# A change to a kernel

A Trainium2 kernel in raw Bass. Each change is traced through the code before it is run; then its result is given, and at the end why.

## The inputs

From the reference program:

~~~python
D_MODEL = 1024
BATCH = 1
SEQ = 256
DEPTH = 1
HEAD_DIM = 64
A_HEADS = 4
B_HEADS = 4
C_HEADS = 8
C_KV_HEADS = 2
A_W = A_HEADS * HEAD_DIM
B_W = B_HEADS * HEAD_DIM
C_QW = C_HEADS * HEAD_DIM
C_KVW = C_KV_HEADS * HEAD_DIM
N_BRANCH = 3
IN_SIZES = (A_W, A_W, A_W, B_W, B_W, B_W, B_HEADS, C_QW, C_KVW, C_KVW, D_MODEL, D_MODEL, D_MODEL)
IN_COLS = sum(IN_SIZES)
MOBA_BLOCK = 256
MOBA_TOPK = 3
Q_BLOCK = 128
WINDOW = 128
NUM_BUCKETS = 32
MAX_DISTANCE = 4096
D_FF = 2816
CONV_WIDTH = 3
EPS = 1e-6
NEG = -1e30
SCALE = HEAD_DIM ** -0.5
MEM_LEN = 256
D_MIX = D_MODEL
D_RWKV = D_MIX // 2
D_CONV = D_MIX - D_RWKV
RWKV_HEAD = 64
RWKV_HEADS = D_RWKV // RWKV_HEAD
CONV_WIDTH_2 = 31
DECAY_LORA = 64
AAA_LORA = 64
MV_LORA = 32
GATE_LORA = 128
XA_HEADS = 4
XA_HEAD_DIM = D_MODEL // XA_HEADS
D_FF_2 = -(-8 * D_MODEL // (3 * 256)) * 256
RMS_EPS = 1e-6
LN_EPS = 1e-5
GN_EPS = 64e-5
DECAY_SCALE = math.exp(-0.5)
N_RWKV_COLS = 3 * D_RWKV + DECAY_LORA + AAA_LORA + GATE_LORA
def setup_inputs(seed=0):
    out = dict(first_inputs(seed))
    for name, value in second_inputs(seed + 1).items():
        if name != "x":
            out[name + "_2"] = value
    return out
def setup_inputs(seed=0):
    import zlib
    import numpy as np
    out = dict(_drawn_inputs(seed))
    spreads = {}
    factors = {'sinks': 3.041, 'conv_b': 2.691, 'conv_ln_b_2': 4.463, 'k_k_2': 7.708, 'lnx_b_2': 5.841}
    for name, (base, spread) in spreads.items():
        noise = np.random.default_rng([zlib.crc32(name.encode()), seed]).standard_normal(out[name].shape)
        drawn = base * np.exp(spread * noise) if base else spread * noise
        out[name] = __import__('jax').numpy.asarray(drawn.astype(out[name].dtype))
    for name, factor in factors.items():
        out[name] = (out[name] * factor).astype(out[name].dtype)
    return out
~~~

## The kernel

This version passes the check below. Parts that the changes do not touch are left out, as marked.

~~~python
import itertools
import math
from contextlib import ExitStack
import numpy as np
import concourse.bass as bass
from concourse import mybir
F32 = mybir.dt.float32
F32R = mybir.dt.float32r
ALU = mybir.AluOpType
ACT = mybir.ActivationFunctionType
AX = mybir.AxisListType
P = 128
T = 256
TT = T // P
D = 1024
KD = D // P
HD = 64
# ... lines 18 to 25 left out
CHUNK = 64
# ... lines 27 to 30 left out
RAW = 4
# ... lines 32 to 39 left out
FIRST_SLAB, _n = {}, 0
# ... lines 41 to 47 left out
FIRST_UNIT, _n = {}, 0
# ... lines 49 to 52 left out
for _name, _count in STAGE_UNITS:
    for _i in range(_count):
# ... lines 55 to 60 left out
        if _slab is None:
# ... lines 62 to 68 left out
VEC, _n = {}, 0
for _name, _count in VEC_PARTS:
    VEC[_name] = _n
    _n += _count
# ... lines 73 to 79 stand in the diff
STAT_AT = {_key: _i + 1 for _i, _key in enumerate(STAT_ORDER)}
ACCS = {"w_o": 0, "down": 1, "out2": 2, "wo2": 3, "down2": 4}
X_READY = {"w_o": 0, "down": 2, "ln_f": 4, "y1": 6, "y3": 8, "y5": 10}
LEVELS = 6
# ... lines 84 to 90 stand in the diff
MASKS, _n = {}, 0
# ... lines 92 to 98 stand in the diff
    MASKS[_name] = (_n, _count)
    _n += _count
LATE_COLS = _n - LATE_AT
MASK_WIDTH = max(MASK_COLS, LATE_AT + LATE_COLS)
# ... lines 103 to 109 left out
MEM_DONE, _n = {}, 0
for _name, _count in MEM_FILL:
    _n += _count
    MEM_DONE[_name] = sum(_n >= _end for _end in MEM_ENDS)
# ... lines 114 to 116 left out
def mem_place(i):
    stage, j = ("mem_a", i) if i < MEM_A else ("mem_b", i - MEM_A) if i < MEM_A + MEM_B else ("mem_c", i - MEM_A - MEM_B)
    return FIRST_SLAB[stage] + j, FIRST_UNIT[stage] + j + (stage == "mem_b" and j >= 2)
ACC_END = {name: FIRST_SLAB[name] + dict(STAGE_SLABS)[name] for name in ACCS}
# ... lines 121 to 127 stand in the diff
    "sumsq_ready", "rms_ready", "xn_ready", "xt_ready", "hT_hi_ready", "hT_lo_ready", "x_ready",
    "dve_step",
    "fb_split", "bias_ps_ready", "bias_row_ready", "fb_ready", "z_ready", "e_ready",
    "log1p_ready", "cum_row_ready", "cum_row_out", "cum_in", "cum_ready", "cum_tok_ready", "forget_ready", "scores_ready", "scores_freed",
# ... lines 132 to 149 left out
        self.engine, self.semaphore, self.count, self.turn, self.per_turn = engine, semaphore, 0, None, 0
# ... lines 151 to 158 left out
def build(nc, x_in, mem_in, weights, fb_w, pairs_vec, vec_in, rows_in, masks_in, late_in, onehot_in, table_in,
          row_small, lora_in, bias_scratch, out):
    with ExitStack() as ctx:
        def sb(name, shape, dt=F32, where=ctx):
            return where.enter_context(nc.sbuf_tensor(name, shape, dt))
        sems = {name: ctx.enter_context(nc.semaphore(name)) for name in SEMAPHORES}
        raw_in = [ctx.enter_context(nc.semaphore(f"raw_in_{s}")) for s in range(RAW)]
        out_freed = [sems["out_freed_0"], sems["out_freed_1"]]
        ps = ctx.enter_context(nc.psum_tensor("ps", [P, 8, 512], F32))
# ... lines 168 to 173 left out
        xn = sb("xn", [P, TT, D])
        shared = ExitStack()
        hT_hi = sb("hT_hi", [P, KD, T], F32R, shared)
        hT_lo = sb("hT_lo", [P, KD, T], F32R, shared)
# ... lines 178 to 184 stand in the diff
        vec = sb("vec", [P, VECS])
        omu = sb("omu", [P, 14])
        stat = sb("stat", [P, 64])
        fbw = sb("fbw", [P, KD * 4])
# ... lines 189 to 191 left out
        def m(name):
            at, width = MASKS[name]
            return masks[:, at:at + width]
# ... lines 195 to 218 left out
        norm_gain = sb("norm_gain", [P, D], F32, feed)
# ... lines 220 to 268 left out
        def bank(b):
            return ps[:, b, :]
        def banks(b, count):
            return ps[:, b:b + count, :].rearrange("p a n -> p (a n)")
        ident, ones_head, ones_all = m("ident"), m("ones_head"), m("ones_all")
        block = ctx.enter_context(nc.Block())
        @block.sync
        def _(sp):
# ... lines 277 to 289 left out
            for t in range(TT):
                for half in range(2):
                    cols = slice(half * 512, half * 512 + 512)
                    sp.wait_ge(sems["x_ready"], X_READY["y5"] + 2 * t + half + 1)
                    sp.dma_start(out[0, t * P:(t + 1) * P, cols], x[:, t, cols]).then_inc(sems["y_out"], 16)
            sp.wait_ge(sems["y_out"], 32 * TT)
        @block.gpsimd
        def _(pool):
            def load_norm_gain(name):
                n = 4 + NORM_GAINS.index(name)
                pool.dma_start(norm_gain[:, :], rows_in[n].partition_broadcast(P)).then_inc(sems["norm_gain_in"], 16)
            pool.wait_ge(sems["x_in_1"], 16)
            for src, dst in ((fb_w, fbw[:, :]), (onehot_in, onehot[:, :, :]), (table_in, table[:, :]),
                             (row_small.partition_broadcast(P), small[:, :])):
                pool.dma_start(dst, src).then_inc(sems["small_in"], 16)
            pool.dma_start(vec[:, :], vec_in).then_inc(sems["consts_in"], 16)
            pool.wait_ge(raw_in[0], 16)
            pool.dma_start(masks[:, MASKS_FIRST:MASK_COLS], masks_in[:, MASKS_FIRST:MASK_COLS])\
                .then_inc(sems["more_masks"], 16)
            def load_row_gain(n, free_after):
                if free_after:
                    pool.wait_ge(sems["x_ready"], free_after)
                pool.dma_start(row_gain[:, :], rows_in[n].partition_broadcast(P)).then_inc(sems["row_gain_in"], 16)
            pool.wait_ge(sems["bias_row_ready"], 2)
            pool.dma_start(bias_scratch[0:4, :], bias_row[0:4, 0, :]).then_inc(sems["bias_rows_out"], 16)
            pool.dma_start(bias_scratch[4:12, :], bias_row[0:8, 1, :]).then_inc(sems["bias_rows_out"], 16)
            pool.wait_ge(sems["bias_rows_out"], 32)
            for first, width in ((0, 2 * P), (2 * P, P)):
                src = bass.AP(bias_scratch.tensor, 0, [[1, P], [BIAS_ROW, 12], [1, width]])
                pool.dma_start(bias[:, :, first:first + width], src).then_inc(sems["bias_in"], 16)
# ... lines 320 to 328 left out
            pool.wait_ge(sems["xt_ready"], 4 * (TRANSPOSED.index("ln2") + 1))
            load_norm_gain("g0")
            for t in range(TT):
                pool.dma_start(xn[:, t, :], mem_in[0, t * P:(t + 1) * P, :]).then_inc(sems["mem_in"], 16)
            pool.dma_start(masks[:, LATE_AT:LATE_AT + LATE_COLS], late_in).then_inc(sems["late_in"], 16)
# ... lines 334 to 340 left out
            pool.wait_ge(sems["x_ready"], X_READY["ln_f"] + TT)
# ... lines 342 to 344 left out
            pool.wait_ge(sems["hT_lo_ready"], KD * FILL["mixed"] + 4)
            load_norm_gain("g2")
            load_row_gain(2, X_READY["y1"] + TT)
            pool.wait_ge(sems["xn_ready"], 2 * TT * (TRANSPOSED.index("g2") + 1))
            load_norm_gain("g4")
            load_row_gain(3, X_READY["y3"] + TT)
        @block.scalar
        def _(act):
# ... lines 353 to 360 stand in the diff
            def splits(last):
                while next_slab[0] <= min(last + AHEAD, SLABS - 1):
                    split(next_slab[0])
                    next_slab[0] += 1
            def sumsq(name, src, waits=None, between=None, tiles=range(TT)):
                q = STATS[name]
                for t in tiles:
                    if t and between:
                        between()
                    if waits:
                        waits(t)
# ... lines 372 to 375 left out
                    if name == "ln1":
                        act.wait_ge(sems["masks_ready"], 16)
                    act.wait_ge(sems["sumsq_ready"], STAT_AT[name, t])
                    A(stat[:, 4 * q + TT + t:4 * q + TT + t + 1], stat[:, 4 * q + t:4 * q + t + 1], ACT.Sqrt,
                      scale=1.0 / D, bias=m("eps")).then_inc(sems["rms_ready"], 1)
            def x_tile(name):
                return lambda t: act.wait_ge(sems["x_ready"], X_READY[name] + t + 1)
            def fill_memory():
                z, col = TRANSPOSED.index("mem"), VEC["mem_g"]
                for k in range(KD):
                    act.wait_ge(sems["xt_ready"], 4 * z + k // 2 + 1)
                    A(hTm_hi[:, k, :], ps[:, k // 2, k % 2 * T:k % 2 * T + T], ACT.Copy,
                      scale=vec[:, col + k:col + k + 1]).then_inc(sems["hT_hi_ready"], 1)
            def fill_part(name, t, half):
                act.wait_ge(sems["xt_ready"], 4 * TRANSPOSED.index(name) + 2 * t + half + 1)
                A(hT_hi[:, 4 * half:4 * half + 4, t * P:(t + 1) * P],
                  bank(transposed_half(t, half)).rearrange("p (k n) -> p k n", k=4), ACT.Copy)\
                    .then_inc(sems["hT_hi_ready"], 2)
# ... lines 394 to 397 left out
            def unit(u, turn=0):
                signal, count = UNIT_SIGNAL[u]
                act.wait_ge(sems[signal], count + 4 * turn)
                return bank(u % 2)
# ... lines 402 to 407 left out
            act.wait_ge(sems["stat_set"], 1)
            root_table(0)
            sumsq("ln1", lambda t: x[:, t, :], lambda t: act.wait_ge(sems[f"x_in_{t}"], 16))
            act.wait_ge(raw_in[0], 16)
# ... lines 412 to 419 stand in the diff
            A(fbw_hi[:, :], fbw[:, :], ACT.Copy).then_inc(sems["fb_hi"], 1)
            splits(2)
            act.wait_ge(sems["bias_ps_ready"], 1)
            A(bias_row[0:4, 0, :], ps[0:4, 6, 0:BIAS_ROW], ACT.Copy).then_inc(sems["bias_row_ready"], 1)
            A(bias_row[0:8, 1, :], ps[0:8, 7, 0:BIAS_ROW], ACT.Copy).then_inc(sems["bias_row_ready"], 1)
            n0, u0 = FIRST_SLAB["qkv"], FIRST_UNIT["qkv"]
            scale = HD ** -0.5
            qkv_parts = ((0, scale), (2, 1.0), ("v", 0), (4, scale), (6, 1.0), ("v", 256), ("kv", 512), (8, scale), (10, scale))
            def qkv_out(i):
                dst, s = qkv_parts[i]
                src = unit(u0 + i).rearrange("p (a n) -> p a n", a=2)
                if dst == "v":
                    evacuated(u0 + i, A(v_tok[:, :, s:s + T], src, ACT.Copy))
# ... lines 433 to 453 left out
            def outputs(g):
                for o in (2 * g, 2 * g + 1):
                    act.wait_ge(sems["pv_ready"], o + 1)
                    A(oT_hi[:, o, :], ps[:, 6 + o % 2, 0:T], ACT.Copy).then_inc(sems["oT_hi_ready"], 1)
# ... lines 458 to 464 left out
            act.wait_ge(sems["more_masks"], 16)
            A(forget[:, 1, :], forget[:, 1, :], ACT.Ln, bias=m("ones_all")[0:4, 0:1]).then_inc(sems["log1p_ready"], 1)
# ... lines 467 to 490 left out
            for k in range(KD):
                act.wait_ge(sems["merged_ready"], k // 2 + 1)
                A(hT_hi[:, k, :], mg[:, k, :], ACT.Copy).then_inc(sems["hT_hi_ready"], 1)
# ... lines 494 to 498 left out
                sumsq("ln2", lambda t: x[:, t, :], x_tile("w_o"), tiles=(t,))
                for half in range(2):
                    fill_part("ln2", t, half)
            def g_high(f, p, turn=0):
                act.wait_ge(sems["prod_ready"], PAIRS * f + p + 1 + 2 * turn)
                A(gT_hi[:, bass.ds(2 * p + 4 * turn, 2), :], ub[:, p % 2, 1, :, :],
                  ACT.Copy).then_inc(sems["g_hi_ready"], 1)
# ... lines 506 to 541 left out
            act.wait_ge(sems["mem_in"], 32)
# ... lines 543 to 554 left out
            sumsq("ln_f", lambda t: x[:, t, :], x_tile("down"), lambda: splits(n_a + 1))
            sumsq("g0", lambda t: x[:, t, :], x_tile("ln_f"))
# ... lines 557 to 567 left out
            def conv_out():
                act.wait_ge(sems["conv_mm"], 1)
                for i in range(4):
                    A(partial[:, i, :], bank(4 + i), ACT.Copy).then_inc(sems["conv_evac"], 1)
# ... lines 572 to 582 left out
            for i in range(11):
# ... lines 584 to 594 left out
                elif i == 4:
# ... lines 596 to 598 left out
                    A(rwide("g"), banks(6, 2), ACT.Copy).then_inc(sems["logw_ready"], 1)
# ... lines 600 to 606 left out
                elif i == 6:
                    act.wait_ge(sems["cum2_ready"], 1)
                    A(rwide("Pinv"), rwide("P"), ACT.Exp, scale=DECAY_SCALE).then_inc(sems["decay_ready"], 1)
                    A(rwide("Pprev"), rwide("Pprev"), ACT.Exp, scale=-DECAY_SCALE).then_inc(sems["decay_ready"], 1)
                    act.wait_ge(sems["decay_ready"], 1)
                    A(rwide("P"), rwide("P"), ACT.Exp, scale=-DECAY_SCALE).then_inc(sems["decay_ready"], 1)
                    act.wait_ge(sems["kkmax_ready"], 1)
                    A(rs[:, :], rs[:, :], ACT.Sqrt).then_inc(sems["kkrs_ready"], 1)
                elif i == 8:
                    conv_out()
                    act.wait_ge(sems["feat_ready"], 1)
                    for t in range(4):
                        A(rt("k", t), rt("k", t), ACT.Copy, scale=vec[:, VEC["r_k"] + t:VEC["r_k"] + t + 1])                            .then_inc(sems["k_weighted"], 1)
# ... lines 620 to 622 left out
            def to_token_rows(n, i, b):
                act.wait_ge(sems["tok_ready"], n)
                A(tok[:, i, :, :].rearrange("p a n -> p (a n)"), banks(b, 2), ACT.Copy).then_inc(sems["tok_evac"], 1)
# ... lines 626 to 646 left out
            A(rwide("Pinv"), banks(6, 2), ACT.Copy).then_inc(sems["mv_evac"], 1)
            for c in range(CHUNKS):
# ... lines 649 to 657 left out
                if c == 1:
# ... lines 659 to 663 left out
                    for t in range(4):
                        A(cacc[:, t, :], cacc[:, t, :], ACT.Silu, bias=vec[:, VEC["ln_b"] + t:VEC["ln_b"] + t + 1],
                          scale=vec[:, VEC["ln_g"] + t:VEC["ln_g"] + t + 1]).then_inc(sems["csilu_ready"], 1)
            act.wait_ge(sems["csilu_ready"], 4)
            act.wait_ge(sems["y_mm"], 1)
            for t in range(4):
                A(hT_hi[:, t, :], cacc[:, t, :], ACT.Copy).then_inc(sems["hT_hi_ready"], 1)
            act.wait_ge(sems["gc_ready"], 1)
            for half in range(2):
                A(rwide("tmp")[:, half * 512:half * 512 + 512], bank(2 + half), ACT.Square).then_inc(sems["gsq_ready"], 1)
# ... lines 674 to 680 left out
            for t in range(4):
                act.wait_ge(sems["y_final"], t // 2 + 1)
                A(hT_hi[:, 4 + t, :], rt("kk", t), ACT.Copy).then_inc(sems["hT_hi_ready"], 1)
# ... lines 684 to 687 left out
            sumsq("g2", lambda t: x[:, t, :], x_tile("y1"))
# ... lines 689 to 692 left out
            def queries(h):
                evacuated(u0 + h, A(q2T[:, 2 * h:2 * h + 2, :].rearrange("p a n -> p (a n)"), unit(u0 + h), ACT.Copy,
                                    scale=(D // 4) ** -0.5))
# ... lines 696 to 707 left out
            def cross_high(h):
                act.wait_ge(sems["xpv_ready"], h + 1)
                for j in range(2):
                    A(hT_hi[:, 2 * h + j, :], ps[:, CROSS_OUT[h], j * T:(j + 1) * T], ACT.Copy)\
                        .then_inc(sems["hT_hi_ready"], 1)
# ... lines 713 to 737 left out
                sumsq("g4", lambda t: x[:, t, :], x_tile("y3"), tiles=(t,))
# ... lines 739 to 757 left out
            def gu_high(p, turn=0):
# ... lines 759 to 765 left out
                A(gT_hi[:, bass.ds(2 * p + 4 * turn, 2), :], src, ACT.Copy).then_inc(sems["g_hi_ready"], 1)
# ... lines 767 to 777 left out
            A(tok[:, 1, 0, :], bank(6), ACT.Square, accum_out=stat[:, 40:41]).then_inc(sems["half_sum"], 1)
            act.wait_ge(sems["slab_used"], ACC_END["down2"])
            col = 4 * STATS["y5"] + 1
            A(tok[:, 1, 1, :], bank(7), ACT.Square, accum_out=stat[:, col:col + 1]).then_inc(sems["sumsq_ready"], 1)
# ... lines 782 to 786 left out
        def _(dve):
# ... lines 788 to 790 left out
            def split(n, turn=0):
                dve.wait_ge(sems["hi_ready"], n + 1 + SLABS_PER_TURN * turn)
                V.tensor_tensor(w_lo[:, n % RAW, :], raw[:, n % RAW, :], w_hi[:, n % RAW, :].bitcast(F32),
                                ALU.subtract).then_inc(sems["lo_ready"], 1)
# ... lines 795 to 802 left out
            def unit(u, turn=0):
                signal, count = UNIT_SIGNAL[u]
                dve.wait_ge(sems[signal], count + 4 * turn)
                return bank(u % 2)
# ... lines 807 to 810 left out
            def inverse_rms(name, t):
                q = STATS[name]
                rms = stat[:, 4 * q + TT + t:4 * q + TT + t + 1]
                dve.wait_ge(sems["rms_ready"], STAT_AT[name, t])
                do(V.reciprocal(rms, rms))
                settle()
                return rms
# ... lines 818 to 832 stand in the diff
                ks, cols = slice(4 * half, 4 * half + 4), slice(t * P, (t + 1) * P)
                V.tensor_tensor(hT_lo[:, ks, cols], bank(transposed_half(t, half)).rearrange("p (k n) -> p k n", k=4),
                                hT_hi[:, ks, cols].bitcast(F32), ALU.subtract).then_inc(sems["hT_lo_ready"], 2)
            def fill_normed(name):
                for t in range(TT):
                    for half in range(2):
                        fill_part(name, t, half, 2 * t + half)
            def normed_memory():
                for t in range(TT):
                    V.tensor_scalar(xn[:, t, :], xn[:, t, :], inverse_rms("mem", t), None, ALU.mult)\
                        .then_inc(sems["xn_ready"], 2)
            def fill_memory():
                z, col = FILL["mem"], VEC["mem_g"]
                for k in range(KD):
                    if k % 2 == 0:
                        dve.wait_ge(sems["hT_hi_ready"], KD * z + k + 2)
                    V.scalar_tensor_tensor(out=hTm_lo[:, k, :], in0=ps[:, k // 2, k % 2 * T:k % 2 * T + T],
                                           scalar=vec[:, col + k:col + k + 1], in1=hTm_hi[:, k, :].bitcast(F32),
                                           op0=ALU.mult, op1=ALU.subtract).then_inc(sems["hT_lo_ready"], 1)
            def fill_low(fill, k, src):
                dve.wait_ge(sems["hT_hi_ready"], KD * fill + k + 1)
# ... lines 854 to 868 stand in the diff
            dve.wait_ge(sems["more_masks"], 16)
            do(V.tensor_scalar(omu[:, :], vec[:, VEC["mu"]:VEC["mu"] + 14], -1.0, 1.0, ALU.mult, ALU.add))
            dve.wait_ge(sems["fb_hi"], 1)
            V.tensor_tensor(fbw_lo[:, :], fbw[:, :], fbw_hi[:, :].bitcast(F32), ALU.subtract)\
# ... lines 873 to 892 left out
            def maxima(g):
# ... lines 894 to 900 left out
                if kind == "C":
                    at = 4 * (g - 2)
# ... lines 903 to 928 left out
            dve.wait_ge(sems["bias_in"], 32)
# ... lines 930 to 935 left out
            V.tensor_tensor_scan(out=forget[:, 3, :], data0=m("ones_all")[0:4, 0:1].broadcast_to([4, T]), data1=forget[:, 2, :],
                                 initial=0.0, op0=ALU.mult, op1=ALU.add).then_inc(sems["cum_row_ready"], 1)
# ... lines 938 to 1009 left out
            def add_acc(name, tiles=range(TT)):
                for t in tiles:
# ... lines 1012 to 1015 left out
                    V.tensor_tensor(x[:, t, :], x[:, t, :], banks(4 + 2 * t, 2), ALU.add).then_inc(sems["x_ready"], 1)
# ... lines 1017 to 1085 left out
            dve.wait_ge(sems["row_gain_in"], 16)
# ... lines 1087 to 1089 left out
                V.scalar_tensor_tensor(out=x[:, t, :], in0=x[:, t, :], scalar=inverse_rms("ln_f", t),
                                       in1=row_gain[:, :], op0=ALU.mult, op1=ALU.mult).then_inc(sems["x_ready"], 1)
# ... lines 1092 to 1145 left out
                        do(V.tensor_tensor_scan(out=rt("P", t), data0=m("scan"), data1=rt("w", t), initial=0.0,
                                                op0=ALU.mult, op1=ALU.add))
# ... lines 1148 to 1165 left out
                    do(V.tensor_copy(pc[:, :, :], r4("P")[:, :, CHUNK - 1:T:CHUNK]))
# ... lines 1167 to 1202 left out
            for level in range(1, LEVELS):
# ... lines 1204 to 1224 left out
                for q in range(2):
                    us = slice(8 * q, 8 * q + 8)
                    if level < LEVELS - 1:
                        dve.wait_ge(sems["t_mm"], 2 * level + q - 1)
                        dve.wait_ge(sems["t_ready"], 2 * level + q - 1)
                        V.tensor_tensor(T_st[:, us, :], T_st[:, us, :], half_bank(4 + q),
                                        ALU.subtract).then_inc(sems["t_ready"], 1)
                for q in range(2):
# ... lines 1233 to 1235 left out
                    V.tensor_tensor(tt_st[:, us, :], tt_st[:, us, :], half_bank(6 + q),
                                    ALU.subtract).then_inc(sems["tt_ready"], 1)
# ... lines 1238 to 1293 left out
            V.tensor_tensor(rwide("w"), rwide("w"), banks(6, 2), ALU.add).then_inc(sems["ysum_ready"], 1)
# ... lines 1295 to 1319 left out
            def add_normed(name, gain, between=None, parts=1, tiles=range(TT)):
                dve.wait_ge(sems["row_gain_in"], 16 * (gain + 1))
                for t in tiles:
# ... lines 1323 to 1326 left out
                    inverse = inverse_rms(name, t)
                    for part in range(parts):
                        cols = slice(part * D // parts, (part + 1) * D // parts)
# ... lines 1330 to 1345 left out
            def cross_low(h):
                dve.wait_ge(sems["hT_hi_ready"], KD * FILL["xa"] + 2 * h + 2)
# ... lines 1348 to 1405 left out
            for half in range(2):
                if half:
                    dve.wait_ge(sems["sumsq_ready"], STAT_AT["y5", 1])
                cols = slice(half * 512, half * 512 + 512)
                do(V.tensor_tensor(xn[:, 1, cols], bank(6 + half), row_gain[:, cols], ALU.mult))
            inverse = inverse_rms("y5", 1)
            for half in range(2):
                cols = slice(half * 512, half * 512 + 512)
# ... lines 1414 to 1416 left out
        def _(pe):
            mm = nc.tensor.matmul
# ... lines 1419 to 1426 left out
            def operand(fill, k):
                pe.wait_ge(sems["hT_lo_ready"], KD * fill + k + 1)
# ... lines 1429 to 1432 left out
            def features(n, u, fill, turn=0, tiles=2, between=None):
                bank_free(u, turn)
                hi, lo = slab(n, turn)
# ... lines 1436 to 1445 left out
            def features_in_steps(n, u):
                bank_free(u)
                hi, lo = slab(n)
# ... lines 1449 to 1458 left out
            def transposes(name, t):
                z = TRANSPOSED.index(name)
                for half in range(2):
                    pe.wait_ge(sems["xn_ready"], 2 * (TT * z + t) + half + 1)
                    for k in range(4):
                        last = nc.tensor.transpose(ps[:, transposed_half(t, half), k * P:(k + 1) * P],
                                                   xn[:, t, (4 * half + k) * P:(4 * half + k + 1) * P], ident)
                    last.then_inc(sems["xt_ready"], 1)
            def transpose_memory():
                pe.wait_ge(sems["xn_ready"], 2 * TT * (TRANSPOSED.index("mem") + 1))
                for k in range(KD):
                    for t in range(TT):
                        last = nc.tensor.transpose(ps[:, k // 2, k % 2 * T + t * P:k % 2 * T + (t + 1) * P],
                                                   xn[:, t, k * P:(k + 1) * P], ident)
                    if k % 2:
                        last.then_inc(sems["xt_ready"], 1)
            def first_features(n, u, waits):
                bank_free(u)
                hi, lo = w_hi[:, n % RAW, :], w_lo[:, n % RAW, :]
# ... lines 1478 to 1486 stand in the diff
                used(last)
            def first_slab(stage, name):
# ... lines 1489 to 1497 stand in the diff
                def product(i, t):
                    hi, lo = slab(n0 + i)
                    by_half = halves and t == 1 and i == count - 1
                    for one, other in itertools.product(range(2), range(2)):
                        half, kk = (one, other) if by_half else (other, one)
                        k = 2 * i + kk
                        a = [part[:, k, t * P:(t + 1) * P] for part in left]
                        w = slice(kk * D + half * 512, kk * D + half * 512 + 512)
                        last = three(bank(4 + 2 * t + half), a, (hi[:, w], lo[:, w]), k == 0, k == 2 * count - 1)
# ... lines 1507 to 1523 left out
            def token_half(stage, name, s, t, between=None):
                n, u, place = FIRST_SLAB[stage] + s, FIRST_UNIT[stage] + s, KD * FILL[name] + 4 * t
                hi, lo = slab(n)
                dst, cols = ps[:, u % 2, t * T:(t + 1) * T], slice(t * P, (t + 1) * P)
                for part, rights in ((hT_hi, (hi, lo)), (hT_lo, (hi,))):
                    for k in range(KD):
                        if s == 0 and k % 4 == 0:
                            pe.wait_ge(sems["hT_hi_ready" if part is hT_hi else "hT_lo_ready"], place + 2 * (k // 4) + 2)
# ... lines 1532 to 1555 left out
            def turn_gu2():
                u = FIRST_UNIT["gu2"] + 1
                pe.wait_ge(out_freed[u % 2], u // 2 + 1)
                turn_first(ub[:, 0, 1, :, :].rearrange("p a n -> p (a n)"), bank(6))
            def token_narrow(n, u, first, width, between=None):
                hi, lo = slab(n)
                at = 0 if width == T else T
                for t in range(TT):
                    if t and between:
                        between()
                    for k in range(KD):
                        w = slice(k * T + first, k * T + first + width)
                        last = three(ps[:, u % 2, at + t * width:at + (t + 1) * width],
# ... lines 1569 to 1589 stand in the diff
            mm(ps[0:4, 6, 0:BIAS_ROW], table[:, 0:4], onehot[:, 0, :], start=True, stop=True)
            mm(ps[0:8, 7, 0:BIAS_ROW], table[:, 4:12], onehot[:, 1, :], start=True, stop=True)\
                .then_inc(sems["bias_ps_ready"], 1)
            n0, u0 = FIRST_SLAB["qkv"], FIRST_UNIT["qkv"]
            def qkv_slab(i, between=None):
# ... lines 1595 to 1610 left out
            def forget_sums():
                pe.wait_ge(sems["more_masks"], 16)
# ... lines 1613 to 1623 left out
                    qtile, ktile = {"A": (pair, 2 + pair), "B": (4 + pair, 6 + pair), "C": (8 + 2 * (g - 2) + pair, 12)}[kind]
# ... lines 1625 to 1677 left out
            def project(branch):
                stage, depth = "proj_" + "abc"[branch], (2, 2, 4)[branch]
                n, u, width = FIRST_SLAB[stage], FIRST_UNIT[stage], (D, D, 512)[branch]
                for q in range(4):
                    if q == 0 or branch == 2 and q == 2:
                        hi, lo = slab(n + q // 2)
                    bank_free(u + q)
                    at = q % 2 if branch == 2 else q
# ... lines 1686 to 1727 left out
            def memory_slab(i):
                n, u = mem_place(i)
                bank_free(u)
                hi, lo = slab(n)
                for c in range(2):
                    for k in range(KD):
                        part = slice(c * P, (c + 1) * P)
                        if i < 4:
                            w = slice(k * T + c * P, k * T + (c + 1) * P)
                            left, right = (hi[:, w], lo[:, w]), (hTm_hi[:, k, :], hTm_lo[:, k, :])
                        else:
                            w = slice(k * T, (k + 1) * T)
                            left, right = (hTm_hi[:, k, part], hTm_lo[:, k, part]), (hi[:, w], lo[:, w])
# ... lines 1741 to 1807 left out
            def pair_products(i):
                left, right = (("beta", "kk"), ("Pinv", "kk"), ("Pinv", "r"), ("beta", "r"))[i]
                if i == 2:
                    pe.wait_ge(sems["r_scaled"], 1)
                for t in range(4):
                    for mt in range(TT):
                        for e in range(2):
                            for half in range(2):
                                rows, cols = slice(64 * e, 64 * e + 64), slice((2 * mt + half) * CHUNK, (2 * mt + half + 1) * CHUNK)
                                at = (2 * t + mt) * CHUNK
# ... lines 1818 to 1831 left out
            def turned_products():
                pe.wait_ge(sems["cacc_ready"], PE_TILES)
                for t in range(4):
                    for mt in range(TT):
                        for half in range(2):
                            cols, at = slice((2 * mt + half) * CHUNK, (2 * mt + half + 1) * CHUNK), (2 * t + mt) * CHUNK
# ... lines 1838 to 1925 left out
            for c in range(CHUNKS):
                mt, rows = c // 2, chunk_rows(c)
                for t, e in heads:
                    at = (2 * t + e) * 64
# ... lines 1930 to 1934 left out
            for c in range(CHUNKS):
# ... lines 1936 to 1960 left out
                if c < CHUNKS - 1:
                    for t, e in heads:
                        at, er = (2 * t + e) * 64, slice(64 * e, 64 * e + 64)
# ... lines 1964 to 1968 left out
                for t, e in heads:
                    at, er, u = (2 * t + e) * 64, slice(64 * e, 64 * e + 64), 8 * e + 2 * t + mt
# ... lines 1971 to 2004 left out
            def cross_transposes(h):
                for qt in range(TT):
                    pe.wait_ge(sems["xnorm"], 2 * h + qt + 1)
                    for mt in range(TT):
                        at = mt * T + qt * P
# ... lines 2010 to 2038 left out
            feed_loop("gu2", "g4")
            token_products("down2", gT, lambda i: pe.wait_ge(sems["g_lo_ready"], PAIRS + i + 1), together=2, halves=True)
def shape_constants():
    j, i = np.arange(P)[:, None], np.arange(P)[None, :]
    same = j // CHUNK == i // CHUNK
    parts = {"ident": j == i, "ones_head": same, "ones_all": np.ones((P, P))}
    c = np.arange(CHUNK)[None, :]
    parts["strict_st"], parts["incl_st"], parts["ident_st"] = j % CHUNK < c, j % CHUNK <= c, j % CHUNK == c
    blocked = np.where(i <= j, 0.0, NEG)
# ... lines 2048 to 2053 stand in the diff
    parts["spread"] = np.concatenate([j == 32 * t + i // HD for t in range(4)], axis=1)
    for level in range(LEVELS):
        b = 1 << level
        r = j % CHUNK
        parts[f"level{level}"] = (r // (2 * b) == c // (2 * b)) & (r % (2 * b) >= b) & (c % (2 * b) < b)
    parts["level0_t"] = (j % CHUNK % 2 == 0) & (c == j % CHUNK + 1)
    masks, late = (np.concatenate([parts[name] for name, _ in names], axis=1).astype(np.float32)
                   for names in (MASK_PARTS, LATE_PARTS))
    dist = np.arange(BIAS_ROW) - (P - 1)
    exact = NUM_BUCKETS // 2
    far = exact + (np.log(np.maximum(dist, 1).astype(np.float32) / np.float32(exact))
                   / np.float32(math.log(4096 / exact)) * np.float32(exact)).astype(np.int32)
# ... lines 2066 to 2070 left out
def kernel(**inputs):
# ... lines 2072 to 2085 left out
    def interleaved(slabs):
        return slabs.reshape(2, PAIRS, P, SLAB).transpose(1, 0, 2, 3).reshape(2 * PAIRS, P, SLAB)
    weights = np.concatenate([
        columns(w_in[:, 0:1536]), columns(w_in[:, 2052:2308]), columns(qc), gates[0:4],
        rows(v["w_pa"][0]), gates[4:8], rows(v["w_pb"][0]), gates[8:12], w_pc.transpose(2, 1, 0, 3).reshape(2, P, SLAB), rows(v["w_o"][0]),
# ... lines 2091 to 2093 left out
        interleaved(gu), rows(v["w_down_2"][0])])
    taps = np.concatenate([v["conv_w"][0], v["conv_b"]], axis=0)
    pairs_vec = taps.reshape(4, 2, PAIRS, 2, P).transpose(4, 2, 1, 3, 0).reshape(P, PAIRS, 16)
    gains = v["norm_gains_2"][0]
    vec = np.concatenate([a.reshape(-1, P) for a in (
# ... lines 2099 to 2105 stand in the diff
    row_small = v["sinks"][0][list(pair_order)]
# ... lines 2107 to 2112 stand in the diff
    arrays = {f"in_{name}": np.ascontiguousarray(a) for name, a in arrays.items()}
    nc = bacc.Bacc("TRN2", target_bir_lowering=False, num_devices=1)
    args = [nc.dram_tensor(name, a.shape, mybir.dt.from_np(a.dtype), kind="ExternalInput").ap()
            for name, a in arrays.items()]
    scratch = nc.dram_tensor("bias_scratch", [16, BIAS_ROW], F32).ap()
# ... lines 2118 to 2121 left out
~~~

## The check

Each version is built for the chip and then run in the instruction-level simulator with its race detector on. The run must end, and the outputs must be finite and agree with the reference within bounds. A version can fail by a data race, a semaphore race, a deadlock, NaN or inf, wrong values, a read of memory that it has not written, or a refusal by the build. The simulator fills memory that was never written with NaN and refuses most reads of bytes that still belong to an earlier tile. The race detector takes semaphore waits and drains, with what follows from them, as order. Queue order serves between TensorE's matmuls and transposes, except in the row-tile case below; on another engine it does not order a compute instruction's write after an earlier compute instruction's read, whatever the distance. It also counts as data races, when nothing orders them, two engines on one PSUM bank and 32-partition quadrant, reads included; two matmuls from different row tiles of one tiling mode into one bank and quadrant; and two Pool instructions in which different Q7 cores both read or both write the same 16 partitions, the cores being counted from each operand's start partition. A wait on an engine's compute instruction covers its earlier compute instructions. Most reads of SBUF or PSUM bytes last written under another tensor's name are refused, padding included.

## Change 1, to the kernel above

~~~diff
--- before.py
+++ after.py
@@ -73,7 +73,7 @@
 VECS = _n
 FILL = {"ln1": 0, "merged": 1, "ln2": 2, "mem": 3, "g0": 4, "mixed": 5, "g2": 6, "xa": 7, "g4": 8}
 TRANSPOSED = ("ln1", "ln2", "mem", "g0", "g2", "g4")
-NORM_GAINS = ("ln1", "ln2", "g0", "g2", "g4")
+NORM_GAINS = ("ln2", "g0", "g2", "g4")
 STATS = {"ln1": 0, "ln2": 1, "mem": 2, "ln_f": 3, "g0": 4, "y1": 5, "g2": 6, "y3": 7, "g4": 8, "y5": 9}
 STAT_ORDER = [(_name, _t) for _name in STATS for _t in range(TT)]
 STAT_ORDER[14:18] = [("y3", 0), ("g4", 0), ("y3", 1), ("g4", 1)]
@@ -84,7 +84,7 @@
 PE_TILES = 2
 TAP_GROUPS = 4
 TAPS_PER_GROUP = 8
-MASK_PARTS = (("ident", P), ("eps", 1), ("ln_eps", 1), ("gn_eps", 1), ("ones_head", P), ("ones_all", P),
+MASK_PARTS = (("ident", P), ("eps", 1), ("ln_eps", 1), ("gn_eps", 1), ("ln1_g", KD), ("ones_head", P), ("ones_all", P),
               ("strict_st", CHUNK), ("incl_st", CHUNK), ("ident_st", CHUNK), ("scan", T),
               ("level0_t", CHUNK), *((f"level{i}", CHUNK) for i in range(LEVELS)),
               ("causal", 384))
@@ -92,7 +92,7 @@
 for _name, _count in MASK_PARTS:
     MASKS[_name] = (_n, _count)
     _n += _count
-MASK_COLS, MASKS_FIRST = _n, P + 3
+MASK_COLS, MASKS_FIRST = _n, P + 3 + KD
 LATE_PARTS = (("ident32", 32), ("heads", 32), ("center", P), ("spread", 4 * P))
 LATE_AT = _n = MASKS["causal"][0]
 for _name, _count in LATE_PARTS:
@@ -121,7 +121,7 @@
 CROSS_TURNED, CROSS_OUT = (4, 5, 0, 2), (6, 7, 1, 0)
 HEAD_GROUPS = (("A", 0), ("B", 4), ("C", 8), ("C", 12))
 SEMAPHORES = (
-    "consts_in", "masks_ready", "x_in_0", "x_in_1", "small_in", "bias_rows_out", "bias_in", "row_gain_in", "norm_gain_in", "more_masks", "stat_set", "first_gain", "gain_spread", "first_hi", "first_lo", "mem_in", "y_out",
+    "consts_in", "masks_ready", "x_in_0", "x_in_1", "small_in", "bias_rows_out", "bias_in", "row_gain_in", "norm_gain_in", "more_masks", "stat_set", "first_hi", "first_lo", "mem_in", "y_out",
     "hi_ready", "lo_ready", "slab_used",
     "first_turned", "first_taps",
     "out_ready", "out_freed_0", "out_freed_1", "acc_ready", "acc_half", "half_sum", "half_bias",
@@ -178,7 +178,6 @@
         shared.close()
         tok = sb("tok", [P, 3, TT, 512])
         state = sb("state", [P, 2, 4, HD])
-        spare = sb("spare", [P, 512])
         row_gain = sb("row_gain", [P, D])
         pvec = sb("pvec", [P, PAIRS, 16])
         masks = sb("masks", [P, MASK_WIDTH])
@@ -353,8 +352,6 @@
             A = nc.scalar.activation
             next_slab = [0]
             act.dma_start(masks[:, 0:MASKS_FIRST], masks_in[:, 0:MASKS_FIRST]).then_inc(sems["masks_ready"], 16)
-            n = 4 + NORM_GAINS.index("ln1")
-            act.dma_start(norm_gain[0:1, :], rows_in[n:n + 1, :]).then_inc(sems["first_gain"], 16)
             def split(n, turn=0):
                 act.wait_ge(raw_in[n % RAW], 16 * (n // RAW + 1) + 16 * turn)
                 A(w_hi[:, n % RAW, :], raw[:, n % RAW, :], ACT.Copy).then_inc(sems["hi_ready"], 1)
@@ -412,8 +409,10 @@
             for half in range(2):
                 cols = slice(half * SLAB // 2, (half + 1) * SLAB // 2)
                 A(w_hi[:, 0, cols], raw[:, 0, cols], ACT.Copy).then_inc(sems["hi_ready" if half else "first_hi"], 1)
-                for t in range(TT):
-                    fill_part("ln1", t, half)
+                act.wait_ge(sems["xt_ready"], 3 + half)
+                for k in range(4 * half, 4 * half + 4):
+                    A(hT_hi[:, k, :], ps[:, 2 + k // 2, k % 2 * T:k % 2 * T + T], ACT.Copy, scale=m("ln1_g")[:, k:k + 1])\
+                        .then_inc(sems["hT_hi_ready"], 1)
             next_slab[0] = 1
             splits(1)
             act.wait_ge(sems["small_in"], 64)
@@ -818,15 +817,10 @@
             def normed(name, tiles=range(TT), parts=1):
                 for t in tiles:
                     inverse = inverse_rms(name, t)
-                    weights_row = norm_gain[:, :]
-                    if name == "ln1":
-                        dve.wait_ge(sems["gain_spread"], 1)
-                        weights_row = banks(6, 2)
-                    else:
-                        dve.wait_ge(sems["norm_gain_in"], 16 * NORM_GAINS.index(name))
+                    dve.wait_ge(sems["norm_gain_in"], 16 * NORM_GAINS.index(name) + 16)
                     for part in range(parts):
                         cols = slice(part * D // parts, (part + 1) * D // parts)
-                        V.scalar_tensor_tensor(out=xn[:, t, cols], in0=x[:, t, cols], scalar=inverse, in1=weights_row[:, cols],
+                        V.scalar_tensor_tensor(out=xn[:, t, cols], in0=x[:, t, cols], scalar=inverse, in1=norm_gain[:, cols],
                                                op0=ALU.mult, op1=ALU.mult).then_inc(sems["xn_ready"], 2 // parts)
             def fill_part(name, t, half, place):
                 dve.wait_ge(sems["hT_hi_ready"], KD * FILL[name] + 2 * place + 2)
@@ -854,15 +848,19 @@
                 V.tensor_tensor(hT_lo[:, k, :], src, hT_hi[:, k, :].bitcast(F32), ALU.subtract)\
                     .then_inc(sems["hT_lo_ready"], 1)
             V.memset(stat[:, 60:61], 1.0).then_inc(sems["stat_set"], 1)
-            V.memset(spare[0:1, 0:P], 1.0).then_inc(sems["stat_set"], 1)
-            normed("ln1")
+            for t in range(TT):
+                V.tensor_scalar(xn[:, t, :], x[:, t, :], inverse_rms("ln1", t), None, ALU.mult).then_inc(sems["xn_ready"], 2)
+            dve.wait_ge(sems["masks_ready"], 16)
             for half in range(2):
                 cols = slice(half * SLAB // 2, (half + 1) * SLAB // 2)
                 dve.wait_ge(sems["hi_ready" if half else "first_hi"], 1)
                 V.tensor_tensor(w_lo[:, 0, cols], raw[:, 0, cols], w_hi[:, 0, cols].bitcast(F32), ALU.subtract)\
                     .then_inc(sems["lo_ready" if half else "first_lo"], 1)
-                for t in range(TT):
-                    fill_part("ln1", t, half, 2 * half + t)
+                for k in range(4 * half, 4 * half + 4):
+                    dve.wait_ge(sems["hT_hi_ready"], KD * FILL["ln1"] + k + 1)
+                    V.scalar_tensor_tensor(out=hT_lo[:, k, :], in0=ps[:, 2 + k // 2, k % 2 * T:k % 2 * T + T],
+                                           scalar=m("ln1_g")[:, k:k + 1], in1=hT_hi[:, k, :].bitcast(F32),
+                                           op0=ALU.mult, op1=ALU.subtract).then_inc(sems["hT_lo_ready"], 1)
             next_slab[0] = 1
             splits(1)
             dve.wait_ge(sems["consts_in"], 16)
@@ -1478,9 +1476,9 @@
                 for c in range(2):
                     for half in range(2):
                         for left, right in ((hi, hT_hi), (hi, hT_lo), (lo, hT_hi)):
-                            if c == 0:
-                                waits(half, left is lo, right is hT_lo)
                             for k in range(4 * half, 4 * half + 4):
+                                if c == 0:
+                                    waits(k, left is lo, right is hT_lo)
                                 w = slice(k * T + c * P, k * T + (c + 1) * P)
                                 last = mm(ps[:, u % 2, c * T:(c + 1) * T], left[:, w], right[:, k, :],
                                           start=(k == 0 and left is hi and right is hT_hi), stop=(k == KD - 1 and left is lo))
@@ -1489,9 +1487,9 @@
                 transposes(name, 0)
                 transposes(name, 1)
                 pe.wait_ge(sems["lo_ready"], FIRST_SLAB[stage] + 1)
-                def ready(half, low_weights, low_rows):
-                    if not low_weights:
-                        pe.wait_ge(sems["hT_lo_ready" if low_rows else "hT_hi_ready"], KD * FILL[name] + 6 + 2 * half)
+                def ready(k, low_weights, low_rows):
+                    if k % 4 == 0 and not low_weights:
+                        pe.wait_ge(sems["hT_lo_ready" if low_rows else "hT_hi_ready"], KD * FILL[name] + 6 + k // 2)
                 first_features(FIRST_SLAB[stage], FIRST_UNIT[stage], ready)
             def token_products(name, left, ready, then=None, together=1, halves=False):
                 n0, count = FIRST_SLAB[name], dict(STAGE_SLABS)[name]
@@ -1569,21 +1567,22 @@
                                      [part[:, k, t * P:(t + 1) * P] for part in (hT_hi, hT_lo)],
                                      (hi[:, w], lo[:, w]), k == 0, k == KD - 1)
                 return last
-            pe.wait_ge(sems["stat_set"], 2)
-            pe.wait_ge(sems["first_gain"], 16)
-            for half in range(2):
-                last = mm(bank(6 + half), spare[0:1, 0:P], norm_gain[0:1, half * 512:half * 512 + 512], start=True, stop=True)
-            last.then_inc(sems["gain_spread"], 1)
             pe.wait_ge(sems["masks_ready"], 16)
-            transposes("ln1", 0)
-            transposes("ln1", 1)
-            def first_ready(half, low_weights, low_rows):
+            for t in range(TT):
+                pe.wait_ge(sems["xn_ready"], 2 * t + 2)
+                for k in range(KD):
+                    last = nc.tensor.transpose(ps[:, 2 + k // 2, k % 2 * T + t * P:k % 2 * T + (t + 1) * P],
+                                               xn[:, t, k * P:(k + 1) * P], ident)
+                    if k % 4 == 3:
+                        last.then_inc(sems["xt_ready"], 1)
+            def first_ready(k, low_weights, low_rows):
+                half = k // 4
                 if low_weights:
                     pe.wait_ge(sems["lo_ready" if half else "first_lo"], 1)
                 elif low_rows:
-                    operand(FILL["ln1"], 4 * half + 3)
+                    operand(FILL["ln1"], k)
                 else:
-                    pe.wait_ge(sems["hT_hi_ready"], KD * FILL["ln1"] + 4 * half + 4)
+                    pe.wait_ge(sems["hT_hi_ready"], KD * FILL["ln1"] + k + 1)
                     pe.wait_ge(sems["hi_ready" if half else "first_hi"], 1)
             first_features(FIRST_SLAB["qkv"], FIRST_UNIT["qkv"], first_ready)
             pe.wait_ge(sems["small_in"], 64)
@@ -2048,6 +2047,7 @@
     parts["causal"] = np.concatenate([blocked, np.zeros((P, P)), blocked], axis=1)
     parts["scan"] = np.broadcast_to(np.arange(T) % CHUNK != 0, (P, T))
     parts["eps"], parts["ln_eps"], parts["gn_eps"] = (np.full((P, 1), e) for e in (EPS, LN_EPS, GN_EPS))
+    parts["ln1_g"] = np.zeros((P, KD))
     parts["ident32"] = j % 32 == np.arange(32)[None, :]
     parts["heads"] = j // HD == np.arange(32)[None, :] % 2
     parts["center"] = (j == i) - same / HD
@@ -2099,7 +2099,7 @@
         v["mem_norm_g_2"], v["mu_first_2"], v["conv_w_2"][0],
         v["conv_b_2"], v["conv_ln_g_2"], v["conv_ln_b_2"], v["w0_2"], v["a0_2"], v["k_k_2"], v["k_a_2"],
         v["r_k_2"], v["lnx_g_2"], v["lnx_b_2"], np.pad(v["b_f"][0], (0, P - 4)))]).T
-    rows_vec = np.stack([v["ln_f"], gains[1], gains[3], gains[5], v["ln1"][0], v["ln2"][0], gains[0], gains[2], gains[4]])
+    rows_vec = np.stack([v["ln_f"], gains[1], gains[3], gains[5], v["ln2"][0], gains[0], gains[2], gains[4]])
     rel = v["rel_bias"]
     table = np.concatenate([np.concatenate([rel[:, 0:4], rel[:, 4:][:, pair_order]], axis=1),
                             np.ones((1, 12), np.float32)])
@@ -2107,6 +2107,8 @@
     lora = np.stack([np.concatenate([v["w_up_2"][0], v["a_up_2"][0]]), v["g_up_2"][0]], axis=1)
     fb = w_in[:, 1536:1540].reshape(KD, P, 4).transpose(1, 0, 2).reshape(P, KD * 4)
     masks, late, onehot = shape_constants()
+    at, width = MASKS["ln1_g"]
+    masks[:, at:at + width] = v["ln1"][0].reshape(KD, P).T
     arrays = {"x": v["x"], "mem": v["mem_2"], "weights": weights, "fb_w": fb, "pairs_vec": pairs_vec, "vec": vec,
               "rows_vec": rows_vec, "masks": masks, "late": late, "onehot": onehot, "table": table, "row_small": row_small,
               "lora": lora}
~~~

### Trace

1. The diff in order.
- `NORM_GAINS` loses "ln1". `rows_vec` shrinks from nine rows to eight.
- `MASK_PARTS` gains `("ln1_g", KD)` after `gn_eps`. `MASKS_FIRST` becomes 128 + 3 + 8 = 139.
- Semaphores `first_gain` and `gain_spread` go, and so does tensor `spare`.
- ACT: the DMA into `norm_gain[0:1]` goes. The ln1 fill becomes eight scaled copies from banks 2 to 5 into `hT_hi[:, k, :]`.
- DVE: `normed` loses its ln1 case and its wait becomes `16 * index + 16`. ln1 becomes a `tensor_scalar` into `xn`. `hT_lo` is filled by eight `scalar_tensor_tensor` from banks 2 to 5.
- PE: `waits` is called per k, `ready` and `first_ready` take k, the two gain matmuls into banks 6 and 7 go, and the ln1 transposes use banks 2 to 5.
- Host: `masks` columns of `ln1_g` are filled from `v["ln1"]`.

2. Do the gain rows still match? `n = 4 + NORM_GAINS.index(name)` gives ln2→4, g0→5, g2→6, g4→7. `rows_vec` is ln_f, gains1, gains3, gains5, ln2, gains0, gains2, gains4, so row 4 is ln2 and row 7 is gains4. The wait for ln2 was 16·1 and is 0 + 16 = 16; for g4 it was 64 and is 48 + 16 = 64. The four counts are the same as before.

3. Who writes `m("ln1_g")` before it is read? Its columns are 131 to 138, inside `masks[:, 0:MASKS_FIRST]`, which ACT's DMA fills with `masks_ready` += 16. ACT waits `masks_ready` 16 in `sumsq` for ln1, ahead of its scaled copies. DVE has the added `dve.wait_ge(sems["masks_ready"], 16)`. The second load starts at 139, so there is no overlap. The host writes `reshape(KD, P).T`, giving [128, 8], where column k holds features k·128 to k·128+127, which matches transposed partition p of block k. Closed by those two waits.

4. Removed waits. `stat_set` is now raised once, and ACT's `wait_ge(sems["stat_set"], 1)` asks for 1. PE's wait for 2 went with its matmuls. The DVE read of `banks(6, 2)` went with the gain matmuls, so the bias matmuls into banks 6 and 7 have no earlier ln1 reader there. The order of `norm_gain`'s ln2 load rests on left-out lines, but its only previous early reader is gone.

5. Transposes by hand. For t = 0, `pe.wait_ge(sems["xn_ready"], 2)`, and DVE's tile 0 adds 2. Blocks k = 0 to 7 go to banks 2,2,3,3,4,4,5,5 at columns `k % 2 * 256 + t * 128`. `xt_ready` becomes 1 at k = 3 and 2 at k = 7. For t = 1 it waits for 4, then 3 at k = 3 and 4 at k = 7. ACT waits `3 + half`. With 3, banks 2 and 3 are complete for both tiles, and PE is writing banks 4 and 5 only. With 4, all are complete. The total of 4 keeps `4 * TRANSPOSED.index(name)` right for ln2. Does PE meet ACT in one bank here? It does not, since the halves split on bank boundaries.

6. Counts of the fills. ACT adds one per k: after the last trip `hT_hi_ready` = 8 = KD. DVE adds one per k: `hT_lo_ready` = 8. PE's `first_ready` asks k + 1 for high rows, and `operand(0, k)` asks `hT_lo_ready` k + 1; at k = 7 both ask 8. In the `first_slab` version, `KD * FILL[name] + 6 + k // 2` gives +6 at k = 0 and +8 at k = 4, as before. No hang appears from these counts: ACT waits only on transposes, DVE on ACT, PE on both.

7. Values. ACT computes hi = rounded(g·ps) into F32R, and DVE computes ps·g − hi. `xn` is x times the inverse rms. The product hi + lo is x·inv·g, as in the old row-wise gain. The operands are legal: a VectorE instruction may take one tensor input from PSUM, and here `in0` is PSUM while `in1` and the scalar are in SBUF.

8. ACT and DVE both read banks 2 to 5. Can they be in one bank together? ACT's loop issues, with no wait between trips:
`A(hT_hi[:, k, :], ps[:, 2 + k // 2, k % 2 * T:k % 2 * T + T], ACT.Copy, ...)`.
DVE's loop waits `dve.wait_ge(sems["hT_hi_ready"], KD * FILL["ln1"] + k + 1)` and then reads the same slice.
- k = 0: DVE waits for 1. That covers ACT's copy of block 0 only. DVE reads bank 2 columns 0 to 255. ACT's next copy, k = 1, reads bank 2 columns 256 to 511.
- k = 1: DVE waits for 2. ACT is then in bank 3; bank 2 is free of ACT.
- k = 2: DVE waits for 3 and reads bank 3, while ACT's k = 3 reads bank 3 too.
- k = 6: DVE waits for 7 and reads bank 5, beside ACT's k = 7 in bank 5.
All four quadrants are covered by both engines.

9. Does some other edge order ACT k = 1 against DVE k = 0? ACT waits on nothing that DVE raises after `hT_lo` work in this loop; its waits are `xt_ready` 3 and 4. DVE's waits before k = 0 are `masks_ready`, `first_hi` 1 and `hT_hi_ready` 1. `first_hi` is raised by the weight copy ahead of ACT's k = 0. None covers ACT's k = 1. DVE's w_lo subtract takes time between them, but time is not order. The pair is unordered in both directions.

10. Disjoint columns do not save it. The Trainium skill's PSUM page says ScalarE-read with VectorE-read on one bank and quadrant raises the collision, disjoint columns included. The check counts reads too. In `fill_memory` the same bank layout is guarded by `if k % 2 == 0:` with a wait for `k + 2`, which covers both blocks of the bank; the new ln1 loop has `k + 1` instead.

11. Space: `spare` gave back 2048 bytes per partition and the masks grow by at most 32, so no space trouble arises. `MASK_WIDTH` and `LATE_AT` follow from the same table.

12. Weighing: counts, gains, masks and values close. The ScalarE and VectorE reads of banks 2 to 5 at even k have no order on any schedule, so the race detector is expected to report a PSUM bank conflict at the first fill. Nothing earlier fails.

Verdict before the run: it fails with a data race (chance of passing: 4 in 100).

### Result

The version failed with a data race.

~~~text
PsumBankConflict: PSUM bank conflict (core 0): DVE READ(ps) and the earlier Activation READ(ps) both use PSUM bank 2, partitions 0-31, and nothing orders them: the earlier instruction is Activation instruction #9 and engine DVE is only synchronized with Activation instructions through #8.
Prior Instruction I-182 : ACT Activation out=[dt.float32r@hT_hi_set+256:[[2048, 128], [1, 256]]] in=[dt.float32@ps_set+1280:[[4096, 128], [1, 256]], 0, dt.float32@masks_set+132:[[1995, 128], [1, 1]], 0] func=ActivationFunctionType.Copy  update:S[hT_hi_ready]++1
Current Instruction I-1096 : DVE TensorScalarPtr wait:S[hT_hi_ready]>=1 out=[dt.float32r@hT_lo_set:[[2048, 128], [1, 256]]] in=[dt.float32@ps_set+1024:[[4096, 128], [1, 256]], dt.float32@masks_set+131:[[1995, 128], [1, 1]], dt.float32@hT_hi_set:[[2048, 128], [1, 256]]] op0=AluOpType.mult reverse0=False op1=AluOpType.subtract reverse1=False apply_transpose=False is_tensor_scalar_addr=False is_scalar_tensor_tensor=True is_tensor_tensor_scan=False negate_second_output=False  update:S[hT_lo_ready]++1
~~~

## Trying a fix

Steps 8 to 10 found this fault. I-1096 on DVE reads block 0 in bank 2 after `hT_hi_ready` 1, which covers ACT through #8; I-182, ACT #9, reads block 1 there. DVE needs the bank's second copy counted before its first read, at every even k.

~~~diff
--- before.py
+++ after.py
@@ -858,5 +858,6 @@
                     .then_inc(sems["lo_ready" if half else "first_lo"], 1)
                 for k in range(4 * half, 4 * half + 4):
-                    dve.wait_ge(sems["hT_hi_ready"], KD * FILL["ln1"] + k + 1)
+                    if k % 2 == 0:
+                        dve.wait_ge(sems["hT_hi_ready"], KD * FILL["ln1"] + k + 2)
                     V.scalar_tensor_tensor(out=hT_lo[:, k, :], in0=ps[:, 2 + k // 2, k % 2 * T:k % 2 * T + T],
                                            scalar=m("ln1_g")[:, k:k + 1], in1=hT_hi[:, k, :].bitcast(F32),
~~~

DVE now waits for 2, 4, 6 and 8 before banks 2, 3, 4 and 5, so both ACT copies of a bank come before either DVE read. ACT needs nothing from DVE's fill within a half, and reaches 4 in the first half and 8 in the second, so no cycle arises. The remaining risk is a conflict hidden behind the first report, such as a left-out user of banks 2 to 7 or of `norm_gain` that relied on a removed wait. Chance of passing: 85 in 100.

The patched version failed with a data race.

~~~text
RaceCondition: Single-core race (core 0)
WRITE(row_gain) without proper synchronization with prior op READ(hT_lo) which is PE instruction #286, but this WRITE is only synchronized with PE instructions through #194. The current op is SDMA packets on SWDGE queue 0 (qPoolDynamic) engines 0,1,2,3,4,5,6,7,8,9,10,11,12,13,14,15 (#12 on engine 0).
Prior Instruction I-2721 :  PE Matmult out=[dt.float32@ps_set+256:[[4096, 128], [1, 256]]] in=[dt.float32r@hT_lo_set+1536:[[2048, 128], [1, 256]], dt.float32r@w_hi_set+1664:[[8192, 128], [1, 128]]] start_tensor_calc=False stop_tensor_calc=False tile_size=(128, 128) tile_position=(0, 0) 
[cut]
~~~

### A second try, on top of the first

The first fault is gone; another that it hid now shows, and the first patch did not address it. The pool queue's DMA into `row_gain` meets I-2721, PE #286, reading `hT_lo` at element 1536, block k = 6; the DMA is ordered only through PE #194. `shared.close()` frees `hT_hi` and `hT_lo`, 8192 bytes each, for reuse while both remain in use. Over them lie `tok` with 12288 bytes, `state` with 2048 and, before the change, `spare` with 2048: 16384 in all. Deleting the `spare` line ends that cover at 14336, so half of `row_gain` falls on blocks 6 and 7 of `hT_lo`. A repair has to keep those 2048 bytes out of `row_gain`. The tensors printed after it hold data while `hT_lo` is in use too, so reordering them would only move the clash; the deleted line is the fault.

~~~diff
--- before.py
+++ after.py
@@ -179,4 +179,5 @@
         tok = sb("tok", [P, 3, TT, 512])
         state = sb("state", [P, 2, 4, HD])
+        spare = sb("spare", [P, 512])
         row_gain = sb("row_gain", [P, D])
         pvec = sb("pvec", [P, PAIRS, 16])
~~~

With `spare` back, `row_gain` starts 16384 bytes past the start of `hT_hi`, just after `hT_lo`, as in the passing kernel. Nothing writes or reads `spare`, so it only holds the place. The new risk is space: the masks still grow by 8 columns, 32 bytes per partition over the passing layout, and left-out tensors may fill nearly everything. A race still hidden behind this one is the other risk; both look small. Chance of passing: 87 in 100.

The patched version passed the check.

The pass confirms both edits together: the fills are ordered per bank and `row_gain` is off `hT_lo`, in the checker, since the patched version was not run on a chip. The second patch cures by placement. Given up is the removal of `spare`. One wait before the first `row_gain` load would not be enough instead: `load_row_gain(2, ...)` and `load_row_gain(3, ...)` come in between later fills, such as "xa" and "g4", so with the overlap each load and each later fill of those blocks would need an order too. The first calls of `load_row_gain` stand in left-out lines, so which readers the first load meets cannot be counted from the printed code beyond what the message names.

## Why change 1 failed

Two faults stood in the change. The first is decided by the Trainium skill's PSUM page: two engines in one bank and quadrant collide, reads and disjoint columns included. Colliding reads mostly get wrong data and the run ends with status 1004, so a chip would be harmed when the reads overlap; this version was not run on one. Before the change, each `fill_part` of ln1 read one whole bank, and DVE's wait covered ACT's copy of that bank.

The second is decided by placement. After `shared.close()`, later tensors take the bytes of `hT_hi` and `hT_lo`, so different names can share live bytes. A DMA into such bytes must be ordered after their last reader, for instance by a semaphore path, or be placed elsewhere. `spare` gave `row_gain` that place before the change, although its own contents served only the gain matmuls. Without it a chip's load could land on low parts that PE has yet to read.

The trace in hindsight. Steps 8 and 9 decided the first result: the count `k + 1`, and the absence of an edge from ACT's k = 1 copy to DVE's k = 0 read. Step 10 set it against `fill_memory`, whose `k + 2` the patched version adopts.

Step 9 is incomplete where it says "DVE's waits before k = 0 are `masks_ready`, `first_hi` 1 and `hT_hi_ready` 1". `inverse_rms` also waits on `rms_ready`, raised by the Sqrt instructions ahead of ACT's copies, so its conclusion stands.

Step 11 is wrong where it says "no space trouble arises". It summed bytes and did not ask what moves down when `spare` goes; the second run showed that `row_gain` does.

The patched version keeps the gain columns, counts and transposes closed in steps 2, 3, 5 and 6, and the check found no fault there. Step 4 left the ln2 gain load to unseen lines; the pass settles that for the checker.

To carry over. When a fill is regrouped so that ScalarE and then VectorE read the same PSUM slices, check for each VectorE read every ScalarE read of the same bank and 32-partition quadrant, not only of the slice: each must be covered by the VectorE read's wait or be ordered after that read. With two slices per bank, and nothing that holds ScalarE's second copy back, a wait that advances by one per slice leaves the first slice of each bank open. When a tensor is deleted, also recount the addresses of the tensors placed after it against any live bytes that they may overlay.
